# A change to a kernel

A Trainium2 kernel in Tile for eight cores. Each change is traced through the code before it is run; then its result is given, and at the end why.

## The inputs

From the reference program:

~~~python
D_MODEL = 1024
BATCH = 1
SEQ = 512
DEPTH = 1
D_CONV = 1024
CONV_K = 31
D_RNN = 1280
LRU_HEADS = 16
LRU_BLOCK = D_RNN // LRU_HEADS
LRU_CONV_K = 4
LRU_C = 8.0
D_FF = ((int(math.ceil(8 * D_MODEL / 3)) + 255) // 256) * 256
IN_SPLITS = (2 * D_CONV, D_RNN, D_RNN, D_MODEL, D_MODEL)
D_IN = sum(IN_SPLITS)
EPS = 1e-6
kernel_name = "hybrid_conformer_conv_rglru_gated_block"
_drawn_inputs = setup_float32
def setup_float32(seed: int = 0) -> dict:
    key = jax.random.key(0)
    ks = jax.random.split(key, 32)
    f32 = jnp.float32
    L = DEPTH
    def nrm(k, shape, fan_in, scale=1.0):
        return jax.random.normal(k, shape, f32) * (scale * fan_in ** -0.5)
    def small(k, shape, s=0.02):
        return jax.random.normal(k, shape, f32) * s
    x = jax.random.normal(ks[0], (BATCH, SEQ, D_MODEL), f32)
    a0 = jax.random.uniform(ks[16], (L, D_RNN), f32, 0.9, 0.999)
    lru_lambda = jnp.log(a0) - jnp.log1p(-a0)
    return {
        "x": x,
        "norm1_g": 1.0 + small(ks[1], (L, D_MODEL)),
        "w_in": nrm(ks[2], (L, D_MODEL, D_IN), D_MODEL),
        "b_in": small(ks[3], (L, D_IN)),
        "conv_dw_w": nrm(ks[4], (L, CONV_K, D_CONV), CONV_K),
        "conv_dw_b": small(ks[5], (L, D_CONV)),
        "conv_ln_g": 1.0 + small(ks[6], (L, D_CONV)),
        "conv_ln_b": small(ks[7], (L, D_CONV)),
        "conv_w_out": nrm(ks[8], (L, D_CONV, D_MODEL), D_CONV),
        "conv_b_out": small(ks[9], (L, D_MODEL)),
        "lru_conv_w": nrm(ks[10], (L, LRU_CONV_K, D_RNN), LRU_CONV_K),
        "lru_conv_b": small(ks[11], (L, D_RNN)),
        "lru_wa": nrm(ks[12], (L, LRU_HEADS, LRU_BLOCK, LRU_BLOCK), LRU_BLOCK),
        "lru_ba": small(ks[13], (L, D_RNN)),
        "lru_wx": nrm(ks[14], (L, LRU_HEADS, LRU_BLOCK, LRU_BLOCK), LRU_BLOCK),
        "lru_bx": small(ks[15], (L, D_RNN)),
        "lru_lambda": lru_lambda,
        "lru_w_out": nrm(ks[17], (L, D_RNN, D_MODEL), D_RNN),
        "w_mix_out": nrm(ks[18], (L, D_MODEL, D_MODEL), D_MODEL),
        "norm2_g": 1.0 + small(ks[19], (L, D_MODEL)),
        "ffn_w1": nrm(ks[20], (L, D_MODEL, D_FF), D_MODEL),
        "ffn_w3": nrm(ks[21], (L, D_MODEL, D_FF), D_MODEL),
        "ffn_w2": nrm(ks[22], (L, D_FF, D_MODEL), D_FF),
        "norm_f_g": 1.0 + small(ks[23], (D_MODEL,)),
    }
def setup_float32(seed=0):
    import zlib
    import numpy as np
    out = dict(_drawn_inputs(seed))
    spreads = {}
    factors = {'norm1_g': 5.179,
     'b_in': 2.971,
     'conv_dw_b': 16.362,
     'conv_ln_g': 40.078,
     'conv_ln_b': 42.212,
     'conv_b_out': 30.379,
     'lru_conv_b': 11.073,
     'lru_ba': 41.321,
     'lru_bx': 35.742,
     'norm2_g': 16.303,
     'norm_f_g': 24.489}
    for name, (base, spread) in spreads.items():
        noise = np.random.default_rng([zlib.crc32(name.encode()), seed]).standard_normal(out[name].shape)
        drawn = base * np.exp(spread * noise) if base else spread * noise
        out[name] = __import__('jax').numpy.asarray(drawn.astype(out[name].dtype))
    for name, factor in factors.items():
        out[name] = (out[name] * factor).astype(out[name].dtype)
    return out
def setup_inputs():
    return {k: jnp.asarray(v).astype(jnp.bfloat16) for k, v in setup_float32(0).items()}
~~~

## The kernel

This version passes the check below.

~~~python
from concourse.replica_groups import get_dma_mask_from_physical, logical_to_physical_core_id
from concourse.libnrt import PhysicalAddress
from concourse.kernels.custom_comms.operand import DstId, remote_transfer
from concourse import bass, mybir
from concourse.masks import make_identity
AF = mybir.ActivationFunctionType
ALU = mybir.AluOpType
E = mybir.EngineType
BF = mybir.dt.bfloat16
F32 = mybir.dt.float32
EIGHT = ("core_a", "core_b", "hbm")
GROUPS = [list(range(8))]
EPS = 1e-6
def input_shard_spec():
    return {
        "conv_dw_w": (None, None, EIGHT),
        "conv_dw_b": (None, EIGHT),
        "lru_conv_w": (None, None, EIGHT),
        "lru_conv_b": (None, EIGHT),
        "lru_wa": (None, EIGHT, None, None),
        "lru_wx": (None, EIGHT, None, None),
        "lru_ba": (None, EIGHT),
        "lru_bx": (None, EIGHT),
        "lru_lambda": (None, EIGHT),
        "ffn_w1": (None, None, EIGHT),
        "ffn_w3": (None, None, EIGHT),
        "ffn_w2": (None, EIGHT, None),
    }
def bc(ap, dim, n):
    a = ap.unsqueeze(dim)
    shape = list(a.shape)
    shape[dim] = n
    return a.broadcast_to(shape)
def kernel(tc, ins, outs):
    nc = tc.nc
    out = outs[0]
    from contextlib import ExitStack
    with ExitStack() as es:
        es.enter_context(nc.allow_low_precision("bf16 activations"))
        es.enter_context(nc.allow_non_contiguous_dma("weight slices"))
        es.enter_context(tc.manual_schedule(engines={E.PE, E.Activation, E.DVE, E.Pool, E.SP}))
        P = es.enter_context(tc.sbuf_pool(name="sb", bufs=1))
        PS = es.enter_context(tc.psum_pool(name="ps", bufs=8))
        reuse = dict(hs="junk0", gel0="junk1", gel1="thg", snd_h0="s8a", snd_h1="s8b",
                     xc="x0", xg="a_sb", xn="T0", un="T1", mb="hT4", squ="u2", sqx="hT6",
                     s1_0="x0", s1_1="x1", s1_2="x2", s3_0="hT0", s3_1="hT1", s3_2="hT2", sl_0="hT3", sl_1="hT4",
                     sl_2="s8a", fT0="a_sb", fT1="u2", fT2="s8b", snd_f0="T0", snd_f1="T1", snd_f2="A0", snd_f3="A1",
                     snd_o0="hT5", snd_o1="hT6", snd_o2="hT0", snd_o3="hT1", jo0="A20", jo1="A21", jo2="hT2", jo3="hT3", th00="x0", th01="x1", th10="x2", th11="x3", tha="y0",
                     snd_g0="y1", snd_g1="u2x", mw2="hold", mw4="junk0", mw6="y0", w13_1="ma1",  IX0="th00", IX1="th10", mult0="y0m", mult1="y1m", w13_0="w_gab")
        def sb(shape, dt, name):
            return P.tile(shape, dt, name=name, tag=reuse.get(name, name))
        def ps(shape=(128, 512), dt=F32):
            return PS.tile(list(shape), dt, name="ps", tag="ps")
        def mm(o, l, r, start, stop, **kw):
            nc.tensor.matmul(o, lhsT=l, rhs=r, start=start, stop=stop, skip_group_check=True, **kw)
        rcv_g = [sb([128, 8, 64], BF, f"rcv_g{b}") for b in range(2)]
        rcv_h = sb([128, 8, 64], BF, "rcv_h")
        rcv_t = sb([128, 2, 64], BF, "rcv_t")
        rcv_u = sb([128, 8, 64], BF, "rcv_u")
        XC = ((0, 1), (1, 2), (2, 4), (4, 6), (6, 8))
        rcv_x = [sb([128, 8, b - a, 64], BF, f"rcv_x{i}") for i, (a, b) in enumerate(XC)]
        xcol = [rcv_x[i][:, :, c - a, :] for i, (a, b) in enumerate(XC) for c in range(a, b)]
        rcv_r = sb([128, 8, 64], F32, "rcv_r")
        NJ = 4
        rcv_f = [sb([128, 1024], BF, f"rcv_f{j}") for j in range(NJ)]
        rcv_o = [sb([128, 1024], BF, f"rcv_o{j}") for j in range(NJ)]
        shared = [*rcv_g, rcv_h, rcv_t, rcv_u, *rcv_x, rcv_r, *rcv_f, *rcv_o]
        cc = es.enter_context(
            tc.collective(replica_groups=GROUPS, shared_outs=[t[:] for t in shared], sems=len(shared))
        )
        nsem = [0]
        def a2a(dst, src):
            s = cc.sems[nsem[0]]
            nsem[0] += 1
            inc = cc.remote_dma_broadcast_einops(dst, src, remote_sem=s, rearrange="R p S f -> S p R f")
            cc.wait_inc(s, inc, acquire=[dst])
        def ag(dst, src):
            s = cc.sems[nsem[0]]
            nsem[0] += 1
            inc = cc.remote_dma_broadcast_einops(dst, src, remote_sem=s, repeat="R p f -> S p R f")
            cc.wait_inc(s, inc, acquire=[dst])
        wz = sb([128, 512], BF, "wz")
        nc.vector.memset(wz[:], 0.0)
        pw = ps()
        for i in range(9):
            mm(pw[:], wz[:, 0:128], wz[:], True, True)
        r1 = sb([8, 128], BF, "r1")
        rA = sb([14, 80], BF, "rA")
        rB = sb([6, 80], BF, "rB")
        rC = sb([34, 128], BF, "rC")
        rD = sb([26, 128], BF, "rD")
        x_sb = [sb([128, 1024], BF, f"x{i}") for i in range(4)]
        for i in range(4):
            (nc.sync if i % 2 == 0 else nc.scalar).dma_start(out=x_sb[i][:], in_=ins["x"][0, i * 128:(i + 1) * 128, :])
            if i == 0:
                nc.sync.dma_start(out=r1[:], in_=ins["norm1_g"][0].rearrange("(k p) -> k p", p=128))
        pid = nc.sync.partition_id()
        b_in = ins["b_in"]
        epst = sb([128, 1], F32, "epst")
        nc.gpsimd.memset(epst[:], EPS)
        hold = sb([128, 1], F32, "hold")
        nc.gpsimd.memset(hold[:], 0.0)
        ident = sb([128, 128], BF, "ident")
        make_identity(nc, ident[:])
        U = sb([128, 4, 540], BF, "U")
        nc.gpsimd.memset(U[:, :, 0:32], 0.0)
        zp = [sb([80, 515], BF, f"zp{h}") for h in range(2)]
        for h in range(2):
            nc.gpsimd.memset(zp[h][:, 0:3], 0.0)
        W4 = sb([128, 4, 8], F32, "W4")
        nc.gpsimd.memset(W4[:], 0.0)
        for o, n in ((4, "lru_lambda"), (0, "lru_ba"), (2, "lru_bx")):
            nc.gpsimd.dma_start(out=rB[o:o + 2, :], in_=ins[n][0].rearrange("(h p) -> h p", p=80))
        wab = [sb([80, 2, 80], BF, n) for n in ("lwa", "lwx")]
        w_in = ins["w_in"][0].rearrange("(k p) c -> p k c", p=128)
        def win(off, per, name, pieces):
            t = sb([128, 8, per], BF, name)
            n = 8 // pieces
            for i in range(pieces):
                nc.sync.dma_start(out=t[:, i * n:(i + 1) * n, :],
                                  in_=w_in[:, i * n:(i + 1) * n, bass.ds(pid * per + off, per)])
            return t
        w_rx = win(2048, 160, "w_rx", 2)
        for j, c in ((0, 2048), (2, 3328)):
            nc.sync.dma_start(out=rA[j:j + 2, :],
                              in_=b_in[0, bass.ds(pid * 160 + c, 160)].rearrange("(h p) -> h p", p=80))
        w_a = win(0, 128, "w_a", 2)
        for j, c in ((32, 0), (33, 1024)):
            nc.sync.dma_start(out=rC[j:j + 1, :], in_=b_in[:, bass.ds(pid * 128 + c, 128)])
        w_g = win(1024, 128, "w_g", 2)
        w_rg = win(3328, 160, "w_rg", 2)
        nc.sync.dma_start(out=rD[0:2, :], in_=b_in[0, bass.ds(pid * 256 + 4608, 256)].rearrange("(b p) -> b p", p=128))
        w_gab = win(4608, 256, "w_gab", 2)
        x_own = sb([64, 1024], BF, "x_own")
        nc.sync.dma_start(out=x_own[:], in_=ins["x"][0, bass.ds(pid * 64, 64), :])
        lw = sb([128, 10, 1024], BF, "lw")
        lwv = ins["lru_w_out"][0].rearrange("(r p) c -> p r c", p=160)
        for i in range(4):
            nc.sync.dma_start(out=lw[:, 2 * i:2 * i + 2, :], in_=lwv[0:128, 2 * i:2 * i + 2, :])
        lwt = ins["lru_w_out"][0].rearrange("(r p) c -> r p c", p=160)
        for i in range(2):
            nc.sync.dma_start(out=lw[:, 8 + i, :], in_=lwt[:, 128 + 16 * i:144 + 16 * i, :])
        bout = sb([1, 1024], BF, "bout")
        nc.sync.dma_start(out=bout[:], in_=ins["conv_b_out"][:, :])
        cw = sb([128, 8, 1024], BF, "cw")
        cwv = ins["conv_w_out"][0].rearrange("(k p) c -> p k c", p=128)
        for i in range(4):
            nc.sync.dma_start(out=cw[:, i * 2:(i + 1) * 2, :], in_=cwv[:, i * 2:(i + 1) * 2, :])
        mwv = ins["w_mix_out"][0].rearrange("(k p) c -> p k c", p=128)
        mwk = [None] * 8
        def load_mix(k, n):
            t = sb([128, n, 1024], BF, f"mw{k}")
            nc.sync.dma_start(out=t[:], in_=mwv[:, k:k + n, :])
            for i in range(n):
                mwk[k + i] = t[:, i, :]
        warm = sb([128, 1], F32, "warm")
        nc.scalar.activation(out=warm[:], in_=epst[:], func=AF.Sqrt)
        ones = sb([128, 128], BF, "ones")
        nc.vector.memset(ones[:], 1.0)
        quad = sb([128, 128], F32, "quad")
        sdel = sb([128, 32], BF, "sdel")
        nc.vector.tensor_tensor(out=sdel[:], in0=ident[:, 0:32], in1=ident[:, 32:64], op=ALU.add)
        for j in (2, 3):
            nc.vector.tensor_tensor(out=sdel[:], in0=sdel[:], in1=ident[:, j * 32:(j + 1) * 32], op=ALU.add)
        sel = sb([128, 32], BF, "sel")
        nc.vector.memset(sel[:, 16:32], 0.0)
        nc.vector.tensor_tensor(out=sel[:, 0:16], in0=sdel[:, 0:16], in1=sdel[:, 16:32], op=ALU.add)
        for q in range(4):
            nc.vector.tensor_copy(out=quad[:, q * 32:(q + 1) * 32], in_=sdel[:])
        def turn(rows, n, w, name):
            t = ps((w, n), BF)
            nc.tensor.transpose(t[:], rows[:], ident[:n, :n])
            c = sb([w, n], F32, name)
            nc.vector.tensor_copy(out=c[:], in_=t[:])
            return c
        ss = [sb([128, 1], F32, f"ss{i}") for i in range(4)]
        rs = [sb([128, 1], F32, f"rs{i}") for i in range(4)]
        dg = [sb([128, 128], BF, f"dg{i}") for i in range(4)]
        junk = [sb([128, 1024], BF, f"junk{i}") for i in range(2)]
        def sq_act(i):
            nc.scalar.activation(out=junk[0][:], in_=x_sb[i][:], func=AF.Square, accum_out=ss[i][:])
        def sq_dve(i):
            nc.vector.scalar_tensor_tensor(out=junk[1][:], in0=x_sb[i][:], scalar=1.0, in1=x_sb[i][:],
                                           op0=ALU.mult, op1=ALU.mult, accum_out=ss[i][:])
        def rsq(i):
            nc.scalar.activation(out=ss[i][:], in_=ss[i][:], func=AF.Sqrt, scale=1.0 / 1024, bias=epst[:])
        def dgs(i):
            nc.vector.reciprocal(out=rs[i][:], in_=ss[i][:])
            nc.vector.tensor_scalar(out=dg[i][:], in0=ident[:], scalar1=rs[i][:], scalar2=None, op0=ALU.mult)
        hTp = [sb([128, 2, 512], BF, f"hT{2 * i}") for i in range(4)]
        hT = [hTp[k // 2][:, k % 2, :] for k in range(8)]
        def turn_x(half):
            tk = [ps() for _ in range(4)]
            for i in range(2):
                for k in range(8):
                    c = k % 2 * 256 + i * 128
                    mm(tk[k // 2][:, c:c + 128], x_sb[half * 2 + i][:, k * 128:(k + 1) * 128],
                       dg[half * 2 + i][:], i == 0 and k % 2 == 0, True)
            return tk
        def evac_x(half, i, tk, ks=(0, 1)):
            o = hTp[i][:, :, half * 256:half * 256 + 256]
            t = tk[i][:].rearrange("p (k t) -> p k t", k=2)
            if i % 2 == 0:
                for k in ks:
                    nc.scalar.activation(out=o[:, k, :], in_=t[:, k, :], func=AF.Copy, scale=g1[:, 2 * i + k:2 * i + k + 1])
            else:
                nc.vector.tensor_tensor(out=o, in0=t, in1=bc(g1[:, 2 * i:2 * i + 2], 2, 256), op=ALU.mult)
        def proj(w, c0, m, t=None, ks=range(8), ts=slice(0, 512)):
            t = ps() if t is None else t
            for k in ks:
                mm(t[:m, 0:ts.stop - ts.start], w[:, k, c0:c0 + m], hT[k][:, ts], k == 0, k == 7)
            return t
        tr1 = ps((128, 8), BF)
        nc.tensor.transpose(tr1[:], r1[:], ident[:8, :8])
        sq_act(0)
        rsq(0)
        sq_dve(1)
        rsq(1)
        dgs(0)
        nc.gpsimd.dma_start(out=rA[4:12, :], in_=ins["lru_conv_w"][0].rearrange("k (h p) -> (k h) p", p=80))
        sq_act(2)
        g1 = sb([128, 8], F32, "g1")
        nc.vector.tensor_copy(out=g1[:], in_=tr1[:])
        dgs(1)
        nc.gpsimd.dma_start(out=rA[12:14, :], in_=ins["lru_conv_b"][0].rearrange("(h p) -> h p", p=80))
        tkA = turn_x(0)
        rsq(2)
        sq_dve(3)
        evac_x(0, 0, tkA, (0,))
        rsq(3)
        evac_x(0, 0, tkA, (1,))
        dgs(2)
        dgs(3)
        nc.gpsimd.dma_start(out=rC[0:31, :], in_=ins["conv_dw_w"][0])
        nc.gpsimd.dma_start(out=rC[31:32, :], in_=ins["conv_dw_b"][:, :])
        for t, n in zip(wab, ("lru_wa", "lru_wx")):
            nc.gpsimd.dma_start(out=t[:], in_=ins[n][0].rearrange("h i j -> i h j"))
        for i in range(1, 4):
            evac_x(0, i, tkA)
        tkB = turn_x(1)
        for i in range(4):
            evac_x(1, i, tkB)
        cA = turn(rA, 14, 80, "cA")
        d4 = sb([80, 8, 80], BF, "d4")
        nc.gpsimd.tensor_tensor(out=d4[:], in0=bc(ident[:80, :80], 1, 8), in1=bc(cA[:, 4:12], 2, 80), op=ALU.mult)
        for o, n in ((2, "conv_ln_g"), (10, "conv_ln_b"), (18, "norm2_g")):
            nc.gpsimd.dma_start(out=rD[o:o + 8, :], in_=ins[n][0].rearrange("(k p) -> k p", p=128))
        half = (slice(0, 256), slice(256, 512))
        trx = [[ps(), ps()], None]
        for k in range(8):
            for h in range(2):
                proj(w_rx, h * 80, 80, trx[0][h], (k,), half[0])
        cB = turn(rB, 6, 80, "cB")
        trx[1] = [ps(), ps()]
        for k in range(8):
            for h in range(2):
                proj(w_rx, h * 80, 80, trx[1][h], (k,), half[1])
        hb = sb([80, 4], F32, "hb")
        nc.vector.tensor_scalar(out=hb[:], in0=cB[:, 0:4], scalar1=0.5, scalar2=None, op0=ALU.mult)
        sp4 = sb([80, 2], F32, "sp4")
        nc.scalar.activation(out=sp4[:], in_=cB[:, 4:6], func=AF.Softplus, scale=-1.0)
        nc.scalar.activation(out=warm[:], in_=epst[:], func=AF.Tanh)
        xb = [sb([80, 512], BF, f"xb{h}") for h in range(2)]
        for h in range(2):
            nc.vector.tensor_scalar(out=zp[h][:, 3:259], in0=trx[0][h][:80, 0:256],
                                    scalar1=cA[:, h:h + 1], scalar2=None, op0=ALU.add)
        nc.scalar.activation(out=zp[0][:, 259:515], in_=trx[1][0][:80, 0:256], func=AF.Identity, bias=cA[:, 0:1])
        nc.vector.tensor_scalar(out=zp[1][:, 259:515], in0=trx[1][1][:80, 0:256], scalar1=cA[:, 1:2], scalar2=None,
                                op0=ALU.add)
        ta = proj(w_a, 0, 128)
        cC = turn(rC, 34, 128, "cC")
        a_sb = sb([128, 512], BF, "a_sb")
        nc.scalar.activation(out=a_sb[:], in_=ta[:], func=AF.Identity, bias=cC[:, 32:33])
        nc.vector.tensor_scalar(out=sp4[:], in0=sp4[:], scalar1=4.0, scalar2=None, op0=ALU.mult)
        hbg = sb([128, 1], F32, "hbg")
        nc.vector.tensor_scalar(out=hbg[:], in0=cC[:, 33:34], scalar1=0.5, scalar2=None, op0=ALU.mult)
        for q in range(2):
            for h in range(2):
                t = ps()
                for k in range(4):
                    mm(t[:80, 0:256], d4[:, 2 * k + h, :], zp[h][:, k + q * 256:k + q * 256 + 256], k == 0, k == 3)
                nc.vector.tensor_scalar(out=xb[h][:, q * 256:q * 256 + 256], in0=t[:80, 0:256],
                                        scalar1=cA[:, 12 + h:13 + h], scalar2=None, op0=ALU.add)
        for g in range(4):
            for j in range(4):
                n = 8 if j < 3 else 7
                src = cC[32 * g:32 * (g + 1), (2 - j) % 4:31:4]
                nc.gpsimd.tensor_scalar(out=W4[32 * j:32 * (j + 1), g, 8 - n:8], in0=src[:, 0:n],
                                        scalar1=0.5, scalar2=None, op0=ALU.mult)
        cL = sb([128, 4, 8, 32], BF, "cL")
        nc.gpsimd.tensor_tensor(
            out=cL[:].rearrange("p g i c -> p (g i) c"),
            in0=bc(sdel[:], 1, 32),
            in1=bc(W4[:].rearrange("p g i -> p (g i)"), 2, 32),
            op=ALU.mult,
        )
        th = [[sb([80, 512], F32, f"th{h}{gi}") for gi in range(2)] for h in range(2)]
        y = [sb([80, 512], F32, f"y{h}") for h in range(2)]
        T = [sb([80, 512], F32, f"T{h}") for h in range(2)]
        A = [sb([80, 512], F32, f"A{h}") for h in range(2)]
        A2 = [sb([80, 512], F32, f"A2{h}") for h in range(2)]
        V = T
        IX = [sb([80, 512], BF, f"IX{h}") for h in range(2)]
        def gates(h):
            for gi in range(2):
                t = ps()
                mm(t[:80, :], wab[gi][:, h, :], xb[h][:], True, True)
                nc.scalar.activation(out=th[h][gi][:], in_=t[:80, :], func=AF.Tanh, scale=0.5,
                                     bias=hb[:, 2 * gi + h:2 * gi + h + 1])
        def decay(h):
            nc.scalar.activation(out=T[h][:], in_=y[h][:], func=AF.Tanh)
            nc.scalar.activation(out=A2[h][:], in_=y[h][:], func=AF.Exp, scale=-2.0)
            nc.scalar.activation(out=A[h][:], in_=y[h][:], func=AF.Exp, scale=-1.0)
        def y_of(h):
            nc.vector.tensor_scalar(out=y[h][:], in0=th[h][0][:], scalar1=1.0, scalar2=sp4[:, h:h + 1], op0=ALU.add,
                                    op1=ALU.mult)
        def ix_of(h):
            nc.vector.scalar_tensor_tensor(out=IX[h][:], in0=th[h][1][:], scalar=1.0, in1=xb[h][:], op0=ALU.add,
                                           op1=ALU.mult)
        def v_of(h):
            nc.vector.scalar_tensor_tensor(out=V[h][:], in0=A2[h][:], scalar=1.0, in1=T[h][:], op0=ALU.add,
                                           op1=ALU.mult)
        tg = proj(w_g, 0, 128, None, range(0, 4))
        gates(0)
        gates(1)
        y_of(0)
        ix_of(0)
        y_of(1)
        proj(w_g, 0, 128, tg, range(4, 8))
        thg = sb([128, 512], BF, "thg")
        nc.scalar.activation(out=thg[:], in_=tg[:], func=AF.Tanh, scale=0.5, bias=hbg[:])
        u2 = sb([128, 512], BF, "u2")
        nc.vector.scalar_tensor_tensor(out=u2[:], in0=thg[:], scalar=1.0, in1=a_sb[:], op0=ALU.add, op1=ALU.mult)
        decay(0)
        decay(1)
        trg = [proj(w_rg, 0, 80), proj(w_rg, 80, 80)]
        for g in range(4):
            for j in range(4):
                o = U[32 * j:32 * (j + 1), g, 28 + j:540]
                i_ = u2[32 * g:32 * (g + 1), 0:512 - j]
                (nc.gpsimd if j == 3 else nc.vector).tensor_copy(out=o, in_=i_)
        ix_of(1)
        mu_ = [sb([80, 512], BF, f"mult{h}") for h in range(2)]
        hs = sb([80, 2, 512], BF, "hs")
        for h in range(2):
            v_of(h)
            nc.scalar.activation(out=mu_[h][:], in_=V[h][:], func=AF.Sqrt, scale=0.25)
        for h in range(2):
            nc.vector.tensor_tensor(out=IX[h][:], in0=IX[h][:], in1=mu_[h][:], op=ALU.mult)
            nc.vector.tensor_tensor_scan(out=hs[:, h, :], data0=A[h][:], data1=IX[h][:], initial=0.0,
                                         op0=ALU.mult, op1=ALU.add)
        cD = turn(rD, 26, 128, "cD")
        hbd = sb([128, 2], F32, "hbd")
        nc.vector.tensor_scalar(out=hbd[:], in0=cD[:, 0:2], scalar1=0.5, scalar2=None, op0=ALU.mult)
        tcv = ps()
        for i in range(8):
            for g in range(4):
                mm(tcv[32 * g:32 * (g + 1), :], cL[:, g, i, :], U[:, g, 4 * i:4 * i + 512], i == 0, i == 7,
                   tile_position=(0, 32 * g))
        snd_u = sb([128, 512], BF, "snd_u")
        nc.scalar.activation(out=snd_u[:], in_=tcv[:], func=AF.Identity, bias=cC[:, 31:32])
        a2a(rcv_u[:], snd_u[:].rearrange("p (s t) -> p s t", s=8))
        nc.scalar.copy(out=warm[:], in_=hold[:])
        load_mix(0, 2)
        load_mix(2, 2)
        squ = sb([128, 8, 64], BF, "squ")
        nc.gpsimd.tensor_tensor(out=squ[:, 0:4, :], in0=rcv_u[:, 0:4, :], in1=rcv_u[:, 0:4, :], op=ALU.mult)
        for h in range(2):
            gel = sb([80, 512], BF, f"gel{h}")
            nc.scalar.activation(out=gel[:], in_=trg[h][:80, :], func=AF.Gelu_apprx_tanh, bias=cA[:, 2 + h:3 + h])
            snd_h = sb([80, 512], BF, f"snd_h{h}")
            nc.vector.tensor_tensor(out=snd_h[:], in0=hs[:, h, :], in1=gel[:], op=ALU.mult)
            sv = snd_h[:].rearrange("p (s t) -> p s t", s=8)
            if h == 0:
                a2a(rcv_h[0:80], sv)
            else:
                s = cc.sems[nsem[0]]
                nsem[0] += 1
                inc = cc.remote_dma_broadcast_einops(rcv_h[80:128], sv[0:48], remote_sem=s,
                                                     rearrange="R p S f -> S p R f")
                for i in range(2):
                    inc += cc.remote_dma_broadcast_einops(rcv_t[:, i, :], sv[48 + 16 * i:64 + 16 * i], remote_sem=s,
                                                          rearrange="R p S f -> S (R p) f")
                cc.wait_inc(s, inc, acquire=[rcv_h[80:128], rcv_t[:]])
        load_mix(4, 2)
        snd_g = [sb([128, 8, 64], BF, f"snd_g{b}") for b in range(2)]
        tha = sb([128, 2, 512], BF, "tha")
        def gate_mm(gi, t=None):
            t = proj(w_gab, gi * 128, 128) if t is None else t
            nc.scalar.activation(out=tha[:, gi, :], in_=t[:], func=AF.Tanh, scale=0.5, bias=hbd[:, gi:gi + 1])
        def gate_fin(gi):
            (nc.vector if gi else nc.gpsimd).tensor_scalar(out=snd_g[gi][:], in0=tha[:, gi, :].rearrange("p (s t) -> p s t", s=8),
                                    scalar1=0.5, scalar2=0.5, op0=ALU.mult, op1=ALU.add)
            a2a(rcv_g[gi][:], snd_g[gi][:])
        nc.scalar.activation(out=squ[:, 4:8, :], in_=rcv_u[:, 4:8, :], func=AF.Square)
        gate_mm(0)
        gate_fin(0)
        tgb = proj(w_gab, 128, 128, None, range(0, 2))
        ps_mu = ps()
        for r in range(8):
            mm(ps_mu[:, 0:64], ones[:], rcv_u[:, r, :], r == 0, r == 7)
        proj(w_gab, 128, 128, tgb, range(2, 4))
        ps_sq = ps()
        for r in range(8):
            mm(ps_sq[:, 0:64], ones[:], squ[:, r, :], r == 0, r == 7)
        proj(w_gab, 128, 128, tgb, range(4, 8))
        ps_b = ps()
        def lru_out():
            for r in range(10):
                rhs = rcv_h[:, r, :] if r < 8 else rcv_t[:, r - 8, :]
                for c in range(8):
                    mm(ps_b[:, c * 64:(c + 1) * 64], lw[:, r, c * 128:(c + 1) * 128], rhs, r == 0 and c == 0, r == 9)
        mu = sb([128, 64], F32, "mu")
        nc.vector.tensor_scalar(out=mu[:], in0=ps_mu[:, 0:64], scalar1=1.0 / 1024, scalar2=None, op0=ALU.mult)
        var = sb([128, 64], F32, "var")
        mu2 = sb([128, 64], F32, "mu2")
        nc.vector.tensor_tensor(out=mu2[:], in0=mu[:], in1=mu[:], op=ALU.mult)
        xc = sb([128, 8, 64], BF, "xc")
        nc.vector.tensor_tensor(out=xc[:], in0=rcv_u[:], in1=bc(mu[:], 1, 8), op=ALU.subtract)
        nc.vector.scalar_tensor_tensor(out=var[:], in0=ps_sq[:, 0:64], scalar=1.0 / 1024, in1=mu2[:], op0=ALU.mult,
                                       op1=ALU.subtract)
        nc.vector.tensor_scalar(out=var[:], in0=var[:], scalar1=0.0, scalar2=EPS, op0=ALU.max, op1=ALU.add)
        nc.scalar.activation(out=var[:], in_=var[:], func=AF.Sqrt)
        nc.scalar.activation(out=warm[:], in_=epst[:], func=AF.Silu)
        rv = sb([128, 64], F32, "rv")
        xg = sb([128, 8, 64], BF, "xg")
        nc.vector.tensor_tensor(out=xg[:], in0=xc[:], in1=bc(cD[:, 2:10], 2, 64), op=ALU.mult)
        nc.vector.reciprocal(out=rv[:], in_=var[:])
        gate_mm(1, tgb)
        xn = sb([128, 8, 64], BF, "xn")
        un = sb([128, 8, 64], BF, "un")
        k4s = (slice(0, 4), slice(4, 8))
        def xn_mul(q):
            nc.vector.tensor_tensor(out=xn[:, k4s[q], :], in0=xg[:, k4s[q], :], in1=bc(rv[:], 1, 4), op=ALU.mult)
        def xn_add(q):
            nc.vector.tensor_tensor(out=xn[:, k4s[q], :], in0=xn[:, k4s[q], :],
                                    in1=bc(cD[:, 10 + 4 * q:14 + 4 * q], 2, 64), op=ALU.add)
            nc.scalar.activation(out=un[:, k4s[q], :], in_=xn[:, k4s[q], :], func=AF.Silu)
        xn_mul(0)
        xn_mul(1)
        xn_add(0)
        gate_fin(1)
        xn_add(1)
        FT = ((0, 128), (128, 128), (256, 96))
        w13, wL = [], []
        def load_up(i, which):
            v = ins[("ffn_w1", "ffn_w3")[which]][0].rearrange("(k p) c -> p k c", p=128)
            if which == 0:
                w13.append(sb([128, 2, 4, 352], BF, f"w13_{i}"))
            if which == 0:
                wL.append(sb([128, 4, 128], BF, f"wL{i}"))
            nc.sync.dma_start(out=w13[i][:, which], in_=v[:, i * 4:(i + 1) * 4, :])
        def pair_cols(i):
            for which in range(2):
                nc.gpsimd.tensor_copy(out=wL[i][:, :, 64 * which:64 * which + 64], in_=w13[i][:, which, :, 256:320])
        load_up(0, 0)
        load_mix(6, 2)
        load_up(0, 1)
        v3 = lambda t: t[:].rearrange("p (c t) -> p c t", c=8)
        ps_a = [ps(), ps()]
        for c in range(8):
            mm(ps_a[c // 4][:, c % 4 * 64:c % 4 * 64 + 64], bout[:, c * 128:(c + 1) * 128], ones[0:1, 0:64], c % 4 == 0,
               False)
        lru_out()
        mb = sb([128, 8, 64], BF, "mb")
        for b in range(2):
            nc.vector.tensor_tensor(out=mb[:, b:8:2, :], in0=v3(ps_b)[:, b:8:2, :], in1=rcv_g[b][:, 4:8, :], op=ALU.mult)
        for h, ks in ((0, range(4)), (1, range(2)), (0, range(4, 8)), (1, range(2, 8))):
            for k in ks:
                for c in range(4 * h, 4 * h + 4):
                    mm(ps_a[h][:, c % 4 * 64:c % 4 * 64 + 64], cw[:, k, c * 128:(c + 1) * 128], un[:, k, :], False, k == 7)
        ps_x = [ps() for _ in range(4)]
        ps_v = ps_x[3][:, 256:320]
        XB = ((0, 0), (1, 0), (2, 0), (2, 64), (3, 0), (3, 64), (0, 64), (0, 128))
        for c, (b, o) in enumerate(XB):
            mm(ps_x[b][:, o:o + 64], x_own[:, c * 128:(c + 1) * 128], ident[:64, :64], c in (0, 1, 2, 4), False)
        ma = [sb([128, 4, 64], BF, f"ma{h}") for h in range(2)]
        for h in range(2):
            k4 = slice(4 * h, 4 * h + 4)
            for b in range(2):
                nc.vector.tensor_tensor(out=ma[h][:, b:4:2, :],
                                        in0=ps_a[h][:, 0:256].rearrange("p (c t) -> p c t", c=4)[:, b:4:2, :],
                                        in1=rcv_g[b][:, 2 * h:2 * h + 2, :], op=ALU.mult)
            nc.vector.tensor_tensor(out=ma[h][:], in0=ma[h][:], in1=mb[:, k4, :], op=ALU.add)
        snd_x = [sb([128, b - a, 64], BF, f"snd_x{i}") for i, (a, b) in enumerate(XC)]
        sqx = sb([128, 8, 64], BF, "sqx")
        def xcols(a, b):
            k, o = XB[a]
            return ps_x[k][:, o:o + (b - a) * 64].rearrange("p (c t) -> p c t", c=b - a)
        def mix(c, ks):
            for k in ks:
                mm(ps_x[XB[c][0]][:, XB[c][1]:XB[c][1] + 64], mwk[k][:, c * 128:(c + 1) * 128],
                   ma[k // 4][:, k % 4, :], False, k == 7)
        for c in range(4):
            mix(c, range(0, 4))
        for i, (a, b) in enumerate(XC):
            for c in range(a, b):
                mix(c, range(4 if c < 4 else 0, 8))
            xq = xcols(a, b)
            nc.vector.tensor_tensor(out=snd_x[i][:], in0=xq, in1=bc(cD[:, 18 + a:18 + b], 2, 64), op=ALU.mult)
            ag(rcv_x[i][:].rearrange("p r c t -> p r (c t)"), snd_x[i][:].rearrange("p c t -> p (c t)"))
            nc.scalar.activation(out=sqx[:, a:b, :], in_=xq, func=AF.Square)
        pair_cols(0)
        load_up(1, 0)
        load_up(1, 1)
        w2 = [sb([n, 1024], BF, f"w2_{i}") for i, (o, n) in enumerate(FT)]
        for t, (o, n) in zip(w2, FT):
            nc.sync.dma_start(out=t[:], in_=ins["ffn_w2"][0, o:o + n, :])
        gF = sb([128, 256], BF, "gF")
        for q in range(4):
            nc.sync.dma_start(
                out=gF[q * 32:(q + 1) * 32, :],
                in_=bc(ins["norm_f_g"][q * 256:(q + 1) * 256], 0, 32),
            )
        x2r = sb([128, 8, 80], BF, "x2r")
        nc.gpsimd.memset(x2r[:, :, 64:80], 0.0)
        up = {2: [ps(), ps()], 0: [ps(), ps()]}
        rt = lambda t: t.rearrange("p (r t) -> p r t", t=64)
        def ffn_up(fi, cs):
            for c in cs:
                w = w13[c // 4][:, :, c % 4, :]
                if fi < 2:
                    for i, t in enumerate(up[fi]):
                        mm(rt(t[:]), w[:, i, fi * 128:fi * 128 + 128], xcol[c], c == 0, c == 7)
                else:
                    mm(rt(up[2][0][:]), wL[c // 4][:, c % 4, :], xcol[c], c == 0, c == 7)
        def ffn_up_rest(cs):
            for c in cs:
                for q in range(4):
                    h = q // 2
                    mm(rt(up[2][1][32 * q:32 * q + 32, 0:256]), w13[c // 4][:, q % 2, c % 4, 320:352],
                       xcol[c][:, 4 * h:4 * h + 4, :], c == 0, c == 7, tile_position=(0, 32 * q))
        nc.scalar.activation(out=warm[:], in_=epst[:], func=AF.Sqrt)
        ffn_up(0, (0, 1))
        for r in range(8):
            mm(ps_v, ones[:], sqx[:, r, :], False, r == 7)
        rstd = sb([128, 64], F32, "rstd")
        nc.scalar.activation(out=rstd[:], in_=ps_v, func=AF.Sqrt, scale=1.0 / 1024, bias=epst[:])
        nc.vector.reciprocal(out=rstd[:], in_=rstd[:])
        ag(rcv_r[:], rstd[:])
        pair_cols(1)
        for a, b in XC:
            nc.scalar.copy(out=x2r[:, a:b, 0:64].rearrange("p c (j t) -> p c t j", j=NJ),
                           in_=xcols(a, b).rearrange("p c (t j) -> p c t j", j=NJ))
        nc.scalar.activation(out=warm[:], in_=epst[:], func=AF.Silu)
        rB_ = rcv_r[:].rearrange("p r t -> p (r t)")
        ffn_up(0, (2, 3))
        ffn_up(2, range(4))
        ffn_up_rest(range(4))
        up[1] = [ps(), ps()]
        ffn_up(1, range(4))
        fT = {}
        stj = lambda t: t.rearrange("k (s t j) -> k s t j", t=16, j=NJ)
        jst = lambda t: t[:].rearrange("k (j s t) -> k s t j", s=8, j=NJ)
        for fi in (2, 0, 1):
            n = FT[fi][1]
            ffn_up(fi, range(4, 8))
            if fi == 2:
                ffn_up_rest(range(4, 8))
            s1 = sb([n, 512], F32, f"s1_{fi}")
            s3 = sb([n, 512], BF, f"s3_{fi}")
            f = sb([n, 512], BF, f"fT{fi}")
            sl = sb([n, 512], BF, f"sl_{fi}")
            def scaled(i):
                s_ = (stj(s1[:]), jst(s3))[i]
                if fi < 2:
                    nc.vector.tensor_tensor(out=s_, in0=stj(up[fi][i][:]), in1=stj(rB_), op=ALU.mult)
                    return
                nc.vector.tensor_tensor(out=s_[0:64], in0=stj(up[2][0][64 * i:64 * i + 64, :]), in1=stj(rB_[0:64, :]),
                                        op=ALU.mult)
                for h in range(2):
                    p = 64 * h + 32 * i
                    nc.vector.tensor_tensor(out=s_[64:96, 4 * h:4 * h + 4], in0=stj(up[2][1][p:p + 32, 0:256]),
                                            in1=stj(rB_[64:96, 256 * h:256 * h + 256]), op=ALU.mult)
            scaled(0)
            nc.scalar.activation(out=jst(sl), in_=stj(s1[:]), func=AF.Silu)
            scaled(1)
            (nc.gpsimd if fi == 2 else nc.vector).tensor_tensor(out=f[:], in0=sl[:], in1=s3[:], op=ALU.mult)
            fT[fi] = f
        nc.scalar.activation(out=warm[:], in_=epst[:], func=AF.Sqrt)
        down = {}
        CHUNKS = {j: ((0, 512), (512, 1024)) for j in range(NJ - 1)}
        CHUNKS[NJ - 1] = ((0, 512), (512, 768), (768, 1024))
        def ffn_down(j, fis, cs=None):
            if j not in down:
                down[j] = [ps() for _ in CHUNKS[j]]
            for fi in fis:
                w = fT[fi][:, j * 128:(j + 1) * 128]
                for c, (a, b) in enumerate(CHUNKS[j]):
                    if cs is None or c in cs:
                        mm(down[j][c][:, 0:b - a], w, w2[fi][:, a:b], fi == 2, fi == 1)
        sfs = {}
        def evac(j, c):
            if j not in sfs:
                sfs[j] = sb([128, 1024], BF, f"snd_f{j}")
            a, b = CHUNKS[j][c]
            if c == 1:
                nc.vector.tensor_copy(out=sfs[j][:, a:b], in_=down[j][c][:, 0:b - a])
            else:
                nc.scalar.copy(out=sfs[j][:, a:b], in_=down[j][c][:, 0:b - a])
        def scatter(j, done=()):
            for c in range(len(CHUNKS[j])):
                if c not in done:
                    evac(j, c)
            sf = sfs[j]
            send_f(j, ((0, 1024),))
        def send_f(j, cols):
            if (j, 0) not in fsem:
                fsem[j, 0] = cc.sems[nsem[0]]
                nsem[0] += 1
                fsem[j, 1] = 0
            for a, b in cols:
                fsem[j, 1] += cc.remote_dma_broadcast_einops(rcv_f[j][:, a:b], sfs[j][:, a:b], remote_sem=fsem[j, 0],
                                                             rearrange="R (S p) f -> S (R p) f")
                if b == 1024:
                    cc.wait_inc(fsem[j, 0], fsem[j, 1], acquire=[rcv_f[j][:]])
        fsem = {}
        ov = out[0].rearrange("(r t j) c -> (r t) j c", r=8, j=NJ)
        so, pg, snd_o = {}, {}, {}
        def weigh(j):
            pg[j] = sb([128, 256], F32, f"pg{j}")
            nc.vector.tensor_tensor(out=pg[j][:], in0=pso[j], in1=gF[:], op=ALU.mult)
        def gather(j, now=True):
            po = pso[j]
            for q in range(4):
                mm(po[32 * q:32 * q + 32], sel[:], rcv_f[j][:, q * 256:(q + 1) * 256], False, True,
                   tile_position=(0, 32 * q))
            jo = sb([128, 256], BF, f"jo{j}")
            so[j] = sb([128, 1], F32, f"so{j}")
            nc.scalar.activation(out=jo[:], in_=po, func=AF.Square, accum_out=so[j][:])
            if now:
                weigh(j)
        def finish(j):
            pp = ps()
            mm(pp[:, 0:1], quad[:], so[j][:], True, True)
            ro = sb([128, 1], F32, f"ro{j}")
            nc.scalar.activation(out=ro[:], in_=pp[:, 0:1], func=AF.Sqrt, scale=1.0 / 1024, bias=epst[:])
            nc.vector.reciprocal(out=ro[:], in_=ro[:])
            so_ = sb([128, 256], BF, f"snd_o{j}")
            nc.vector.tensor_scalar(out=so_[:], in0=pg[j][:], scalar1=ro[:], scalar2=None, op0=ALU.mult)
            snd_o[j] = so_
        def collect(js):
            sems = {j: cc.sems[nsem[0] + i] for i, j in enumerate(js)}
            nsem[0] += len(js)
            for arm in tc.SwitchCoreId([E.Pool, E.SP]):
                rank = arm.logical % 8
                me = arm.pa.phys
                to = logical_to_physical_core_id(arm.logical - rank, arm.node_id_4)
                pa = PhysicalAddress.from_phys(to, node_id=arm.node_id_4)
                mask = get_dma_mask_from_physical(me, to)
                bits = [b for b in range(16) if mask >> b & 1]
                bits = bits[::len(bits) // 8]
                for j in js:
                    cc.remote_dma_fused([
                        remote_transfer(
                            dst_ids=[DstId(rid=pa.rid, pnc=pa.pnc)],
                            dma_engine_mask=1 << bits[2 * q] | 1 << bits[2 * q + 1],
                            remote_sem=sems[j].sem,
                            src=snd_o[j][32 * q:32 * q + 16, :],
                            dst=rcv_o[j][16 * rank:16 * rank + 16, q * 256:(q + 1) * 256],
                        )
                        for q in range(4)
                    ])
                if rank == 0:
                    for j in js:
                        cc.wait_inc(sems[j], 64, acquire=[rcv_o[j][:]])
                        nc.sync.dma_start(out=ov[:, j, :], in_=rcv_o[j][:])
        pso = {}
        def residual(j):
            pso[j] = ps()[:, 0:256]
            for c in range(2):
                for q in range(4):
                    mm(pso[j][32 * q:32 * q + 32, c * 128:c * 128 + 128], x2r[:, 2 * q + c, j * 16:j * 16 + 32], ident[:],
                       c == 0, False, tile_position=(0, 32 * q))
        FO = (2, 0, 1)
        ffn_down(0, (2, 0))
        ffn_down(1, (2, 0))
        ffn_down(0, (1,))
        scatter(0)
        ffn_down(1, (1,))
        scatter(1)
        residual(0)
        ffn_down(2, FO)
        scatter(2)
        gather(0)
        ffn_down(3, FO, (0,))
        evac(3, 0)
        ffn_down(3, FO, (1,))
        evac(3, 1)
        send_f(3, ((0, 512),))
        ffn_down(3, FO, (2,))
        evac(3, 2)
        send_f(3, ((512, 1024),))
        finish(0)
        for j in (1, 2):
            residual(j)
            gather(j)
        residual(3)
        finish(1)
        finish(2)
        gather(3)
        finish(3)
        collect(range(NJ))
~~~

## The check

Each version is built for the chip and then run in the instruction-level simulator with its race detector on. The run must end, and the outputs must be finite and agree with the reference within bounds. A version can fail by a data race, a semaphore race, a deadlock, NaN or inf, wrong values, a read of memory that it has not written, or a refusal by the build. The simulator fills memory that was never written with NaN and refuses most reads of bytes that still belong to an earlier tile. Tile gives a tile its slot at its first write; tiles of one tag take their slots in the order in which the code first writes them, while other ready work may be reordered; a deadlock over slots is found when the kernel is built.

## Change 1, to the kernel above

~~~diff
--- before.py
+++ after.py
@@ -649,12 +649,11 @@
                 pa = PhysicalAddress.from_phys(to, node_id=arm.node_id_4)
                 mask = get_dma_mask_from_physical(me, to)
                 bits = [b for b in range(16) if mask >> b & 1]
-                bits = bits[::len(bits) // 8]
                 for j in js:
                     cc.remote_dma_fused([
                         remote_transfer(
                             dst_ids=[DstId(rid=pa.rid, pnc=pa.pnc)],
-                            dma_engine_mask=1 << bits[2 * q] | 1 << bits[2 * q + 1],
+                            dma_engine_mask=sum(1 << b for b in bits[q::4]),
                             remote_sem=sems[j].sem,
                             src=snd_o[j][32 * q:32 * q + 16, :],
                             dst=rcv_o[j][16 * rank:16 * rank + 16, q * 256:(q + 1) * 256],
@@ -662,8 +661,10 @@
                         for q in range(4)
                     ])
                 if rank == 0:
+                    total = sum(get_dma_mask_from_physical(logical_to_physical_core_id(arm.logical + r, arm.node_id_4),
+                                                           me).bit_count() for r in range(8))
                     for j in js:
-                        cc.wait_inc(sems[j], 64, acquire=[rcv_o[j][:]])
+                        cc.wait_inc(sems[j], total, acquire=[rcv_o[j][:]])
                         nc.sync.dma_start(out=ov[:, j, :], in_=rcv_o[j][:])
         pso = {}
         def residual(j):
~~~

### Trace

1. The diff, hunk by hunk.
- Hunk 1 drops `bits = bits[::len(bits) // 8]` and sets each transfer's `dma_engine_mask` to the bits in `bits[q::4]`. It touches the engine sets of the four transfers in each `cc.remote_dma_fused`, and thereby the increments on `sems[j]`.
- Hunk 2 computes `total` on rank 0 and waits for it instead of 64. It touches the four waits on `sems[0..3]`, the acquire of `rcv_o[j]` and the output DMA behind it.
- No tile, tag, PSUM bank or slice changes.

2. What did the old constant count? Each transfer named two engines, `1 << bits[2 * q] | 1 << bits[2 * q + 1]`. There are four transfers per sender and eight senders: 2 × 4 × 8 = 64. That fits one increment per participating engine. The Trainium skill states for ordinary DMA that each participating engine's last descriptor is a strongly ordered +1, landing after that engine's data. The inner code of `remote_dma_fused` is not printed. A fixed +2 per transfer would also give 64, so the constant alone does not exclude it, but a count by mask is the reading that suits a per-engine mask argument.

3. Engine sets by hand. The old stride `len(bits) // 8` yields eight entries both for 8 set bits (stride 1) and 16 (stride 2).
- With 16 bits: q=0 takes 0,4,8,12; q=1 takes 1,5,9,13; q=3 takes 3,7,11,15. That is 16 increments per sender.
- With 8 bits: q=0 takes entries 0 and 4, q=3 takes 3 and 7. That is 8 per sender.

Are two transfers given one engine? The residues modulo 4 are disjoint and cover the list, so the four masks partition `bits`. Nonadjacent engines are no new form, since the old stride of 2 produced them.

4. Can 16 rows be split over the new sets? The source is `snd_o[j][32 * q:32 * q + 16, :]`: 16 partitions of 256 bf16, 512 bytes each. Four engines take four rows each and two take eight. Both divide 16, so there are no uneven shares at 8 or 16 bits. Another mask size, such as 12, would give three engines; the function's body is left out, so its possible sizes are not settled by the text.

5. Does `total` equal what the senders emit? A sender of rank r computes `get_dma_mask_from_physical(me, to)`, with `to` the physical id of `arm.logical - rank`. Rank 0 computes the mask from `logical_to_physical_core_id(arm.logical + r, arm.node_id_4)` to its own `me`.
- For r=0 both ends are rank 0; the self transfer is issued too, as the loop over `js` precedes `if rank == 0`.
- For r=3 the source is logical base+3, destination base.
- For r=7 it is base+7 to base.

The argument order is source first in both places, so an asymmetric mask would still match. The senders count bits in `range(16)` while `total` uses `bit_count()`; they differ only if a bit above 15 is set, and nothing printed shows one on a core with 16 engines. All-16 masks give 128, all-8 give 64, and a mixture gives its exact sum.

6. Can a wait pass early? Each j has its own `sems[j]`, taken from `cc.sems[nsem[0] + i]`, and `nsem` advances by four. The number of shared tensors, which sets `sems`, is unchanged. Each semaphore receives only the increments for its j, and `total` is all of them. No subset reaches it, so `rcv_o[j]` is complete before `nc.sync.dma_start(out=ov[:, j, :], in_=rcv_o[j][:])`.

7. Are the bytes and names sound? Rank r writes rows 16r to 16r+15, columns 256q to 256q+255, so 8 × 4 rectangles fill 128 × 1024 without overlap. Rank 7 ends at row 127. `snd_o[j]` is written by `finish(j)` before `collect`. `arm`, `me` and the two helper functions are in scope; the generator's `r` is local.

8. Does the greater engine count clash with other traffic? All engines already serve ordinary DMAs, which the Trainium skill says interleave on the same 16. The kernel uses no DMA transpose, so the hazard with remote writes does not arise.

9. Weighing. The riskiest place is the new wait: a count too high hangs rank 0, one too low lets the output DMA read early. It is closed by `total` summing the same function, with the same source and destination, that each sender uses to build `bits`, whose quarters partition it. The residual risk is an unprinted rule of the fused transfer on increments or engine count, which would show as a hang or a refusal. The forecast is that the version passes with unchanged values.

Verdict before the run: it passes the check (chance of passing: 80 in 100).

### Result

The version passed the check.

## Why change 1 passed

A near version deadlocked:

~~~text
concourse.bass_interp.DeadlockException: Deadlock detected!
 Core 0 deadlocked waiting for Sem116 (collective_15_88), sem=96 is_ge 128 in instruction I-10449
 Core 0 deadlocked waiting for Sem97 (barrier_Pool_Activation_PE_DVE_SP_release), sem=0 is_ge 1 in instruction I-10329
~~~

From that version to this one:

~~~diff
--- before.py
+++ after.py
@@ -662,6 +662,8 @@
                     ])
                 if rank == 0:
+                    total = sum(get_dma_mask_from_physical(logical_to_physical_core_id(arm.logical + r, arm.node_id_4),
+                                                           me).bit_count() for r in range(8))
                     for j in js:
-                        cc.wait_inc(sems[j], 8 * len(bits), acquire=[rcv_o[j][:]])
+                        cc.wait_inc(sems[j], total, acquire=[rcv_o[j][:]])
                         nc.sync.dma_start(out=ov[:, j, :], in_=rcv_o[j][:])
         pso = {}
~~~

The easiest place to break is the count that rank 0 announces. Each sender builds its engine sets from `get_dma_mask_from_physical(me, to)`, and `bits[q::4]` splits every set bit among the four transfers, so a sender adds one increment per bit of its own mask. `cc.wait_inc` only declares that count; the output DMA, a later read of `rcv_o[j]`, waits for it.

The near version announced `8 * len(bits)`, with `bits` being rank 0's mask to itself. Its message shows the wait needing 128, so that mask has 16 bits, while the semaphore stopped at 96. The eight masks therefore sum to 96: they depend on the sender's place. A mixture of four 16-bit and four 8-bit masks would give 96, but that split is an inference; no run prints the masks.

The passing line sums `get_dma_mask_from_physical(logical_to_physical_core_id(arm.logical + r, arm.node_id_4), me).bit_count()` over eight ranks, with the source first as in the senders, and so announces what arrives. The earlier kernel's 64 held because each of its four transfers named two engines, `bits[2 * q]` and `bits[2 * q + 1]`, so every sender used eight engines whatever the size of its mask. The rule comes from the code and the message: announced count equals the sum of the senders' engine counts.

On a chip. No chip run of this version is shown, and a pass in the simulator leaves that open.

The trace in hindsight. The forecast was right. Step 5 decided it: it compared both mask calls, source first, and allowed that "a mixture gives its exact sum". The near version's 96 against 128 fits that mixture. The near version's message settles the doubt of step 2 on increments: two per transfer would give 8 × 4 × 2 = 64, not 96, so the count follows the mask. The pass settles, for the checker, the doubt in step 9 about an unprinted rule of the fused transfer. Recounted: 2 × 4 × 8 = 64, 16 × 8 = 128, 8 × 8 = 64, rows up to 127; all stand. Steps 2 and 4 rested on the unprinted bodies of `remote_dma_fused` and the mask function, and said so.

To carry over. When a remote transfer's engine mask comes from the sender's position, check that the receiver's announced count sums each sender's own mask, rather than multiplying the receiver's mask size by the number of senders.
